# A change to a kernel

A Trainium2 kernel in Tile. Each change is traced through the code before it is run; then its result is given, and at the end why.

## The reference

~~~python
import jax, jax.numpy as jnp
from jax import lax
import numpy as np
D_MODEL = 1024
BATCH = 1
SEQ = 1024
DEPTH = 1
DEC_BATCH = 8
DEC_SEQ = 8
PAST_LEN = 8192
PAGE_SIZE = 128
N_META = 16
D_CONV = D_MODEL
D_POOL = D_MODEL
CONV_WIDTH = 31
POOL_WINDOWS = (2, 4, 8, 16)
N_POOL_GROUPS = len(POOL_WINDOWS)
POOL_GROUP = D_POOL // N_POOL_GROUPS
POOL_MAX = max(POOL_WINDOWS)
CONV_BUF = CONV_WIDTH - 1
POOL_BUF = POOL_MAX - 1
RMS_EPS = 1e-6
LN_EPS = 1e-5
SPLITS = (D_CONV, D_CONV, D_CONV, D_POOL, D_POOL, D_MODEL, D_MODEL)
D_IN = sum(SPLITS)
kernel_name = "gated_conformer_conv_multiscale_pool_decoder_step"
def rmsnorm(x, g):
    xf = x.astype(jnp.float32)
    y = xf * lax.rsqrt(jnp.mean(xf * xf, axis=-1, keepdims=True) + RMS_EPS)
    return (y * g.astype(jnp.float32)).astype(x.dtype)
def layernorm(x, g, b):
    xf = x.astype(jnp.float32)
    mu = jnp.mean(xf, axis=-1, keepdims=True)
    var = jnp.mean(jnp.square(xf - mu), axis=-1, keepdims=True)
    y = (xf - mu) * lax.rsqrt(var + LN_EPS)
    return (y * g.astype(jnp.float32) + b.astype(jnp.float32)).astype(x.dtype)
def causal_depthwise_conv(u, buf, w, b):
    ext = jnp.concatenate([buf.astype(u.dtype), u], axis=1)
    y = lax.conv_general_dilated(ext, w[:, None, :].astype(u.dtype), window_strides=(1,), padding='VALID',
                                 dimension_numbers=('NWC', 'WIO', 'NWC'), feature_group_count=u.shape[-1])
    return y + b.astype(u.dtype), ext[:, -CONV_BUF:]
def multiscale_pool(u, buf, start_pos):
    T = u.shape[1]
    ext = jnp.concatenate([buf.astype(u.dtype), u], axis=1)
    cs = jnp.cumsum(ext.astype(jnp.float32), axis=1)
    cs = jnp.pad(cs, ((0, 0), (1, 0), (0, 0)))
    hi = cs[:, POOL_BUF + 1:POOL_BUF + 1 + T]
    pos = start_pos + jnp.arange(T)
    outs = []
    for g, w in enumerate(POOL_WINDOWS):
        sl = slice(g * POOL_GROUP, (g + 1) * POOL_GROUP)
        lo = cs[:, POOL_BUF + 1 - w:POOL_BUF + 1 - w + T, sl]
        cnt = jnp.minimum(w, pos + 1).astype(jnp.float32)[None, :, None]
        outs.append((hi[..., sl] - lo) / cnt)
    mean = jnp.concatenate(outs, axis=-1)
    return (mean - u.astype(jnp.float32)).astype(u.dtype), ext[:, -POOL_BUF:]
def mixer_layer(x, buf_conv, buf_pool, start_pos, norm_g, w_in, conv_w, conv_b, ln_g, ln_b,
                w_conv_out, w_pool_mix, pool_scale, w_pool_out, w_out):
    h = rmsnorm(x, norm_g)
    z = jnp.einsum('btd,de->bte', h, w_in)
    idx = np.cumsum(SPLITS)[:-1].tolist()
    a_val, a_gate, a_silu, p_in, p_silu, g_a, g_b = jnp.split(z, idx, axis=-1)
    u = a_val * jax.nn.sigmoid(a_gate)
    c, new_conv = causal_depthwise_conv(u, buf_conv, conv_w, conv_b)
    c = jax.nn.silu(layernorm(c, ln_g, ln_b)) * jax.nn.silu(a_silu)
    br_a = jnp.einsum('btc,cd->btd', c, w_conv_out)
    pooled, new_pool = multiscale_pool(p_in, buf_pool, start_pos)
    B_, T_ = pooled.shape[:2]
    pg = pooled.reshape(B_, T_, N_POOL_GROUPS, POOL_GROUP)
    q = jnp.einsum('btgc,gce->btge', pg, w_pool_mix).reshape(B_, T_, D_POOL)
    q = q * pool_scale * jax.nn.silu(p_silu)
    br_b = jnp.einsum('btc,cd->btd', q, w_pool_out)
    merged = jax.nn.sigmoid(g_a) * br_a + jax.nn.sigmoid(g_b) * br_b
    return x + jnp.einsum('btd,de->bte', merged, w_out), new_conv, new_pool
def run_trunk(x, bufs_conv, bufs_pool, start_pos, norm_g, w_in, conv_w, conv_b, ln_g, ln_b,
              w_conv_out, w_pool_mix, pool_scale, w_pool_out, w_out, final_g):
    new_c, new_p = [], []
    for l in range(DEPTH):
        x, nc, npool = mixer_layer(x, bufs_conv[l], bufs_pool[l], start_pos, norm_g[l], w_in[l], conv_w[l],
                                   conv_b[l], ln_g[l], ln_b[l], w_conv_out[l], w_pool_mix[l], pool_scale[l],
                                   w_pool_out[l], w_out[l])
        new_c.append(nc)
        new_p.append(npool)
    return rmsnorm(x, final_g), jnp.stack(new_c), jnp.stack(new_p)
def setup_inputs(seed: int = 0) -> dict:
    key = jax.random.key(seed)
    ks = jax.random.split(key, 20)
    f32 = jnp.float32
    nrm = lambda k, s, sc: jax.random.normal(k, s, f32) * sc
    return {
        'x_prompt': nrm(ks[0], (BATCH, SEQ, D_MODEL), 1.0),
        'x_sample': nrm(ks[1], (DEC_BATCH, DEC_SEQ, D_MODEL), 1.0),
        'state_conv': nrm(ks[2], (DEPTH, DEC_BATCH, CONV_BUF, D_CONV), 0.5),
        'state_pool': nrm(ks[3], (DEPTH, DEC_BATCH, POOL_BUF, D_POOL), 1.0),
        'meta_tokens': nrm(ks[4], (N_META, D_MODEL), 1.0),
        'norm_g': 1.0 + nrm(ks[5], (DEPTH, D_MODEL), 0.1),
        'w_in': nrm(ks[6], (DEPTH, D_MODEL, D_IN), D_MODEL ** -0.5),
        'conv_w': nrm(ks[7], (DEPTH, CONV_WIDTH, D_CONV), CONV_WIDTH ** -0.5),
        'conv_b': nrm(ks[8], (DEPTH, D_CONV), 0.01),
        'ln_g': 1.0 + nrm(ks[9], (DEPTH, D_CONV), 0.1),
        'ln_b': nrm(ks[10], (DEPTH, D_CONV), 0.01),
        'w_conv_out': nrm(ks[11], (DEPTH, D_CONV, D_MODEL), D_CONV ** -0.5),
        'w_pool_mix': nrm(ks[12], (DEPTH, N_POOL_GROUPS, POOL_GROUP, POOL_GROUP), POOL_GROUP ** -0.5),
        'pool_scale': 1.0 + nrm(ks[13], (DEPTH, D_POOL), 0.1),
        'w_pool_out': nrm(ks[14], (DEPTH, D_POOL, D_MODEL), D_POOL ** -0.5),
        'w_out': nrm(ks[15], (DEPTH, D_MODEL, D_MODEL), D_MODEL ** -0.5),
        'final_g': 1.0 + nrm(ks[16], (D_MODEL,), 0.1),
    }
def reference(x_prompt, x_sample, state_conv, state_pool, meta_tokens, norm_g, w_in, conv_w, conv_b,
              ln_g, ln_b, w_conv_out, w_pool_mix, pool_scale, w_pool_out, w_out, final_g):
    B = x_prompt.shape[0]
    meta = jnp.broadcast_to(meta_tokens.astype(x_prompt.dtype)[None], (B, N_META, D_MODEL))
    xp = jnp.concatenate([meta, x_prompt], axis=1)
    zc = jnp.zeros((DEPTH, B, CONV_BUF, D_CONV), x_prompt.dtype)
    zp = jnp.zeros((DEPTH, B, POOL_BUF, D_POOL), x_prompt.dtype)
    yp, new_state_conv_prompt, new_state_pool_prompt = run_trunk(
        xp, zc, zp, 0, norm_g, w_in, conv_w, conv_b, ln_g, ln_b, w_conv_out, w_pool_mix,
        pool_scale, w_pool_out, w_out, final_g)
    y_prompt = yp[:, N_META:]
    y_sample, new_state_conv_sample, new_state_pool_sample = run_trunk(
        x_sample, state_conv, state_pool, PAST_LEN, norm_g, w_in, conv_w, conv_b, ln_g, ln_b,
        w_conv_out, w_pool_mix, pool_scale, w_pool_out, w_out, final_g)
    return (y_prompt, y_sample, new_state_conv_prompt, new_state_pool_prompt,
            new_state_conv_sample, new_state_pool_sample)
_drawn_inputs = setup_inputs
def setup_inputs(seed=0):
    import zlib
    import numpy as np
    out = dict(_drawn_inputs(seed))
    spreads = {}
    factors = {'conv_b': 8.0, 'ln_b': 30.904}
    for name, (base, spread) in spreads.items():
        noise = np.random.default_rng([zlib.crc32(name.encode()), seed]).standard_normal(out[name].shape)
        drawn = base * np.exp(spread * noise) if base else spread * noise
        out[name] = __import__('jax').numpy.asarray(drawn.astype(out[name].dtype))
    for name, factor in factors.items():
        out[name] = (out[name] * factor).astype(out[name].dtype)
    return out
~~~

## The kernel

This version passes the check below. Parts that the changes do not touch are left out, as marked.

~~~python
from collections import deque
from contextlib import ExitStack
import concourse.bass as bass
import concourse.tile as tile
from concourse import mybir
from concourse._compat import with_exitstack
F32 = mybir.dt.float32
F32R = mybir.dt.float32r
AF = mybir.ActivationFunctionType
ALU = mybir.AluOpType
AX = mybir.AxisListType
P = 128
D = 1024
NK = D // P
NQ = NK // 2
META = 16
SEQ = 1024
TP = META + SEQ
DB, DS = 8, 8
TS = DB * DS
TALL = TP + TS
N1 = TALL // 3
T2 = TALL - META
CW = 31
CB = CW - 1
PB = 15
HM, HP, HS = META // 2, SEQ // 2, TS // 2
HT = HM + HP + HS
H2 = HP + HS
UNITS1 = ((0, HT // 2), (HT // 2, HT))
UNITS2 = ((HM, HM + H2 // 2), (HM + H2 // 2, HT))
UNITS3 = ((0, H2 // 2), (H2 // 2, H2))
ES = CB + DS
PS = PB + DS
WINDOWS = (2, 4, 8, 16)
RMS_EPS = 1e-6
LN_EPS = 1e-5
NSLOT, NWS, NOP, NZ = 34, 10, 6, 11
WARM = 8
NX = 6
BLOCKS = "g0 v0 p6 p7 g1 v1"
ORDER = "g1 v1 g2 v2 g3 v3 q0 q1 q2 q3 b0 b1 b2 b3 a0 a1 a2 a3 s0 s1 s2 s3"
LEAD_LOAD, LEAD_SUM, LEAD_SPLIT = 8, 5, 4
T_PRODUCT = 3.0
ON_DVE = ("q4",)
def t_op(n):
    return 0.22 + n / 960
VG, GG, SG, PG, PSG, GAG, GBG = (8 * i for i in range(7))
OFF_NG, OFF_CB, OFF_LG, OFF_LB, OFF_PS, OFF_CW = 0, 8, 16, 24, 32, 40
NPAR = 40 + NK * CW
# ... lines 51 to 72 left out
):
    nc = tc.nc
    act, dve, pe, pool, sp = nc.scalar, nc.vector, nc.tensor, nc.gpsimd, nc.sync
    const = ctx.enter_context(tc.tile_pool(name="const", bufs=1))
    wp = ctx.enter_context(tc.tile_pool(name="wp", bufs=1))
    sl = ctx.enter_context(tc.tile_pool(name="sl", bufs=NSLOT))
    sm = ctx.enter_context(tc.tile_pool(name="sm", bufs=2))
    dram = ctx.enter_context(tc.tile_pool(name="dram", bufs=1, space=bass.MemoryType.DRAM))
    ps2 = ctx.enter_context(tc.tile_pool(name="ps2", bufs=4, space=bass.MemoryType.PSUM))
    def slot(name, shape=(T2,), dt=F32):
        return sl.tile([P, *shape], dt, tag="slot", name=name, bufs=NSLOT)
    def bank2(name):
        return ps2.tile([P, 2, 512], F32, tag="bank2", name=name, bufs=4)
    ctx.enter_context(tc.manual_schedule(engines={e.engine for e in (act, dve, pe, pool, sp)}))
    pv = const.tile([P, NPAR], F32, name="pv")
    ones32 = slot("ones32", (P,))
    ones = const.tile([P, P], F32R, name="ones")
    pool.memset(ones32, 1.0 / D)
    pool.tensor_copy(ones, ones32)
    def col(off, i):
        return pv[:, off + i : off + i + 1]
    def split(dst_h, dst_l, src):
        act.copy(dst_h, src)
        dve.tensor_tensor(dst_l, src, dst_h.bitcast(F32), ALU.subtract)
    def split_dma(dst_h, dst_l, src):
        act.copy(dst_h, src)
        act.mul(dst_l, dst_h.bitcast(F32), -1.0)
        pool.dma_start(out=dst_l, in_=src, accum_op=ALU.add)
    def half_raw(name):
        return wp.tile([P, NQ, P], F32, tag="ws", name=name, bufs=NWS)
    def op_tile(name, shape):
        return wp.tile([P, *shape], F32R, tag="wop", name=name, bufs=NOP)
    def half(name, n=HT, dt=F32):
        return wp.tile([P, n], dt, tag="z", name=name, bufs=NZ, padded_shape=[P, HT])
    def half2(name, n):
        return half(name, n).rearrange("p (a b) -> p a b", a=2)
    def v3(ap, n):
        return ap.rearrange("p (a b) -> p a b", b=n)
    def gemm(out, w, xs, units, ks, first, last):
        for k in ks:
            for i, (a, b) in enumerate(((0, 0), (0, 1), (1, 0))):
                for u, (lo, hi) in enumerate(units):
                    pe.matmul(
                        out[:, u, : hi - lo],
                        w(k, a),
                        xs(k, b)[:, lo:hi],
                        start=first and k == ks[0] and i == 0,
                        stop=last and k == ks[-1] and i == 2,
                        skip_group_check=True,
                    )
    due = []
    clock = {"pe": 0.0, "dve": 0.0, "step": 0}
    def defer(steps, run):
        due.append((clock["step"] + steps, run))
    def step(us):
        clock["step"] += 1
        clock["pe"] += us
        for x in [x for x in due if x[0] <= clock["step"]]:
            due.remove(x)
            x[1]()
    def refine(r, a, t):
        dve.tensor_tensor(t, r, r, ALU.mult)
        dve.scalar_tensor_tensor(t, t, -0.5, a, ALU.mult, ALU.mult)
        dve.scalar_tensor_tensor(r, t, 1.5, r, ALU.add, ALU.mult)
    def totals(s, n, name):
        return total_products(total_parts(s, n, name), n, name)
    def total_parts(s, n, name):
        hl = [slot(f"sum{x}_{name}", (2, n), F32R) for x in "hl"]
        split(hl[0], hl[1], s)
        return hl
# ... lines 143 to 156 left out
        act.activation(r, r, AF.Exp, scale=-0.5)
# ... lines 158 to 164 left out
    def scale_x(k, h, c):
        src = xs[k][:, h, c]
        hi, lo = xg[h][k][:, 0, c], xg[h][k][:, 1, c]
        act.mul(hi, src, col(OFF_NG, k))
        dve.scalar_tensor_tensor(lo, src, col(OFF_NG, k), hi.bitcast(F32), ALU.mult, ALU.subtract)
    warm = bank2("warm")
    for _ in range(WARM):
        pe.matmul(warm[:, 0, :P], ones32, ones32, start=True, stop=True)
    NF = 4
    d_raw = dram.tile([NK, P, 2, HT], F32, name="d_raw")
# ... lines 175 to 181 left out
    def raw_part(i, lo, hi):
        return w_raw[i][lo // NQ][:, lo % NQ : (hi - 1) % NQ + 1]
    def load_first(i, lo, hi):
        sp.dma_start(out=raw_part(i, lo, hi), in_=w_in[PG + i][:, lo:hi])
    def split_first(i, lo, hi):
        split(ws[i][0][:, lo:hi], ws[i][1][:, lo:hi], raw_part(i, lo, hi))
    def load_x(k, h, c):
        sp.dma_start(out=xs[k][:, h, c], in_=xT[k, :, h * HT + c.start : h * HT + c.stop])
# ... lines 190 to 204 left out
    def keep_raw(j, h, ps):
        z = half(f"rawp{j}{h}")
        act.copy(v3(z, HT // 2), ps[:, :, : HT // 2])
        act.dma_start(out=d_raw[j][:, h], in_=z)
    def plain(out, w, h, ks):
        gemm(
            out,
            lambda k, s: w[s][:, k],
            lambda k, s: xg[h][k][:, s],
            UNITS1,
            ks,
            ks[0] == 0,
            ks[-1] == NK - 1,
        )
# ... lines 219 to 237 left out
    def squares(ks):
        for k in ks:
            if k == 0:
                act.activation(xsum, xs[0], AF.Square)
            else:
                sq = slot(f"xsq{k}", (2, HT))
                act.activation(sq, xs[k], AF.Square)
                dve.tensor_tensor(xsum, xsum, sq, ALU.add)
# ... lines 246 to 249 left out
        ps = bank2(f"pp{i}0")
# ... lines 251 to 255 left out
    def plain1(i):
        outs[i] = bank2(f"pp{i}1")
        plain(outs[i], ws[i], 1, every)
    plain1(0)
# ... lines 260 to 262 left out
    hx = [[], []]
    def split_x(h, ks, how):
        for k in ks:
            t = slot(f"hx{h}{k}", (2, HT), F32R)
            how(t[:, 0], t[:, 1], xs[k][:, h])
            hx[h].append(t)
    def norm_x(ks):
        for k in ks:
            dve.scalar_tensor_tensor(xs[k], xs[k], col(OFF_NG, k), rms, ALU.mult, ALU.mult)
            split_x(0, (k,), split)
    plain1(1)
    keep_raw(1, 1, outs[1])
    plain1(2)
    norm_x((0,))
    keep_raw(2, 1, outs[2])
    norm_x((1, 2, 3))
    plain1(3)
    keep_raw(3, 1, outs[3])
# ... lines 281 to 283 left out
    norm_x((7,))
    split_x(1, (0, 1), split)
    plain1(5)
    keep_raw(5, 1, outs[5])
    split_x(1, (2, 3, 4, 5, 6, 7), split)
    todo = deque()
    def spend(n, count=1):
        clock["dve"] += count * t_op(n)
    def push(group, soon=False):
        todo.insert(1 if soon and todo else len(todo), deque(group))
    def fill(until=None):
        while todo and (until is None or clock["dve"] < until):
            if not todo[0]:
                todo.popleft()
                continue
            cost, run = todo[0].popleft()
            clock["dve"] += cost
            run()
    class Block:
        def __init__(self, src, name):
            self.name, self.src = name, src
        def load(self):
            self.raw = [half_raw(f"raw{b}_{self.name}") for b in range(2)]
            for b in range(2):
                sp.dma_start(out=self.raw[b], in_=self.src[:, b * NQ : (b + 1) * NQ])
        def split(self, how=split_dma):
            self.op = []
            for b in range(2):
                o = op_tile(f"w{b}_{self.name}", (2, NQ, P))
                how(o[:, 0], o[:, 1], self.raw[b])
                self.op.append(o)
        def __call__(self, k, s):
            return self.op[k // NQ][:, s, k % NQ]
    class Weights:
        def __init__(self, src, name):
            self.name = name
            a, b, c, d = (x[:, i * NQ : (i + 1) * NQ] for x in src for i in range(2))
            self.src = {"a": ("a", a), "q3": ("c", c), "q2": ("d", d), "b": ("b", b)}
            self.raw, self.op = {}, {}
        def load(self, what):
            if what in self.src:
                key, src = self.src[what]
                self.raw[key] = half_raw(f"{key}_{self.name}")
                sp.dma_start(out=self.raw[key], in_=src)
        def sum(self, what):
            sums = {"q3": (("q3", "a", "c"),), "q2": (("q1", "c", "d"), ("q2", "q1", "a")), "q4": (("q4", "q2", "b"),)}
            for key, x, y in sums.get(what, ()):
                self.raw[key] = half_raw(f"{key}_{self.name}")
                dve.tensor_tensor(self.raw[key], self.raw[x], self.raw[y], ALU.add)
                spend(512)
        def split(self, what):
            o = op_tile(f"wo{what}_{self.name}", (2, NQ, P))
            if what in ON_DVE:
                split(o[:, 0], o[:, 1], self.raw[what])
                spend(512)
            else:
                split_dma(o[:, 0], o[:, 1], self.raw[what])
            self.op[what] = o
    queue = []
    def prepare(t):
        for lead, f in (
            (LEAD_LOAD, Weights.load),
            (LEAD_SUM, Weights.sum),
            (LEAD_SPLIT, Weights.split),
        ):
            if 0 <= t + lead < len(queue):
                w, what = queue[t + lead]
                f(w, what)
    def product(out, w, t, units, first, last):
        prepare(clock["t"])
        gemm(out, lambda k, s: w[:, s, k], lambda k, s: t[k][:, s], units, tuple(range(NQ)), first, last)
        clock["t"] += 1
        step(T_PRODUCT)
    def seven(w, units, put):
        n = units[0][1] - units[0][0]
        name = w.name
        def product_of(out, what, t, first, last):
            product(out, w.op.pop(what), t_ops[t], units, first, last)
        def keep(what):
            z = half2(f"{what}_{name}", 2 * n)
            act.copy(z, x[:, :, :n])
            return z
        x = bank2(f"px_{name}")
        product_of(x, "a", "11", True, False)
        yield
        v = bank2(f"pv_{name}")
        product_of(v, "q3", "T3", True, False)
        yield
        y = bank2(f"py_{name}")
        act.copy(y[:, :, :n], x[:, :, :n])
        fill(clock["pe"])
        product_of(x, "q2", "T2", False, False)
        c2 = keep("c2")
        fill(clock["pe"])
        product_of(y, "b", "21", False, True)
        put(0, 0, y[:, :, :n])
        fill(clock["pe"])
        product_of(x, "q1", "T1", False, False)
        c4 = keep("c4")
        fill(clock["pe"])
        yield
        fill(clock["pe"] - t_op(2 * n))
        dve.scalar_tensor_tensor(c4, v[:, :, :n], -1.0, c4, ALU.mult, ALU.subtract)
        spend(2 * n)
        product_of(x, "q4", "22", False, True)
        put(0, 1, x[:, :, :n])
        yield
        fill(clock["pe"])
        product_of(v, "d", "T4", False, True)
        put(1, 1, c4)
        yield
        dve.scalar_tensor_tensor(c2, v[:, :, :n], -1.0, c2, ALU.mult, ALU.subtract)
        spend(2 * n)
        put(1, 0, c2)
        fill(clock["pe"])
    d_pool, d_q, d_sga, d_sgb, d_sa, d_c, d_tb = (
        dram.tile([NK, P, 2, H2], F32, name=f"d_{x}") for x in ("pool", "q", "sga", "sgb", "sa", "c", "tb")
    )
    st = ctx.enter_context(tc.tile_pool(name="st", bufs=2))
    def parts(z):
        return z[:, :HM], z[:, HM : HM + HP], z[:, HM + HP :]
    def parts4(z):
        return z[:, :HM], z[:, HM : HM + HP], v3(z[:, HM + HP :], DS)
    lraw = {}
    def pool_load(j):
        if j < NK:
            lraw[j] = [half(f"lraw{j}{h}") for h in range(2)]
            for h in range(2):
                sp.dma_start(out=lraw[j][h], in_=d_raw[j][:, h])
            lraw[j].append(st.tile([P, DB, PB], F32, tag="pst", name=f"pst{j}", bufs=3))
            sp.dma_start(out=lraw[j][2], in_=spool[j])
    def pool_work(j):
        w = WINDOWS[j // 2]
        cur = []
        def start():
            e = slot(f"pe{j}", (TP,))
            es = st.tile([P, DB, PS], F32, tag="pes", name=f"pes{j}", bufs=2)
            cur.extend((e, es, e, es))
            stage = lraw[j][2]
            for h in range(2):
                dst = (
                    e[:, h * HM : (h + 1) * HM],
                    e[:, META + h * HP : META + (h + 1) * HP],
                    es[:, h * DB // 2 : (h + 1) * DB // 2, PB:],
                )
                for o, r, f in zip(dst, parts4(lraw[j][h]), parts4(rms[:, h])):
                    if j < NX:
                        dve.tensor_tensor(o, r, f, ALU.mult)
                    else:
                        dve.tensor_copy(o, r)
            pool.tensor_copy(es[:, :, :PB], stage)
            pool.tensor_copy(stage, es[:, :, DS:])
            defer(2, lambda: sp.dma_start(out=o_pp[j], in_=e[:, TP - PB : TP]))
            defer(1, lambda: sp.dma_start(out=o_ps[j], in_=stage))
        def window(d):
            lo = 2 * d - 1
            s, ss = cur[2:]
            cur[2] = slot(f"pw{j}_{d}", (TP,))
            cur[3] = st.tile([P, DB, PS], F32, tag="pws", name=f"pws{j}_{d}")
            dve.tensor_tensor(cur[2][:, lo:], s[:, lo:], s[:, lo - d : TP - d], ALU.add)
            dve.tensor_tensor(cur[3][:, :, lo:], ss[:, :, lo:], ss[:, :, lo - d : PS - d], ALU.add)
        def last():
            e, es, s, ss = cur
            o = slot(f"pool{j}", (2, H2))
            dve.scalar_tensor_tensor(
                o[:, :, :HP], v3(s[:, META:], HP), 1.0 / w, v3(e[:, META:], HP), ALU.mult, ALU.subtract
            )
            for h in range(2):
                c = slice(h * DB // 2, (h + 1) * DB // 2)
                dve.scalar_tensor_tensor(
                    v3(o[:, h, HP:], DS), ss[:, c, PB:], 1.0 / w, es[:, c, PB:], ALU.mult, ALU.subtract
                )
            defer(1, lambda: sp.dma_start(out=d_pool[j], in_=o))
        work = [(0.0, lambda: pool_load(j + 1)), (2 * (t_op(HP) + 0.5), start)]
        d = 1
        while d < w:
            work.append((t_op(TP) + t_op(DB * PS), lambda d=d: window(d)))
            d *= 2
        work.append((t_op(SEQ) + t_op(TS), last))
        return work
    def flat(z):
        return z.rearrange("p a b -> p (a b)")
    def gate_pair(i, base, name, func, dst, keep=None, n=H2):
        def put(b, h, z):
            o = z
            if not b:
                o = half2(f"z{name}{i}{b}{h}", n)
            act.activation(o, z, func)
            if keep is None:
                act.dma_start(out=dst[2 * i + b][:, h], in_=flat(o))
            else:
                keep[2 * i + b, h] = flat(o)
        return [(w_in[base + 2 * i], w_in[base + 2 * i + 1], f"{name}{i}", UNITS2 if n == H2 else UNITS1, put)]
    glu_gate, pool_gate = {}, {}
    def value_pair(i):
        def put(b, h, z):
            glu(2 * i + b, h, glu_gate.pop((2 * i + b, h)), z)
            if (b, h) in ((0, 1), (1, 0)):
                Conv(2 * i + b)
        return [(w_in[VG + 2 * i], w_in[VG + 2 * i + 1], f"v{i}", UNITS1, put)]
    csum = []
    d_e = dram.tile([NK, P, CB + TP], F32, name="d_e")
    d_es = dram.tile([NK, P, DB, DS], F32, name="d_es")
    zeros = const.tile([P, CB], F32, name="zeros")
    pool.memset(zeros, 0.0)
    for i in range(NK):
        sp.dma_start(out=d_e[i][:, :CB], in_=zeros)
    class Conv:
        fetched, keep = [], False
        def __init__(self, i):
            self.i = i
            work = [(t_op(SEQ) if k else 0.75, lambda k=k: self.taps(k)) for k in range(CW)]
            work.insert(20, (0.0, self.join))
            work.insert(0, (0.0, self.sample_load))
            work += [(1.5, lambda b=b: self.sample(b)) for b in range(0, DB, 2)]
            push(work + [(0.0, self.store)])
            chunks.append(self)
            Conv.more()
        @staticmethod
        def more():
            for x in chunks:
                if len(Conv.fetched) < 2 and not hasattr(x, "e"):
                    Conv.fetched.append(x)
                    x.fetch()
        def fetch(self):
            i = self.i
            e = self.e = slot(f"ce{i}", (CB + TP,))
            sp.dma_start(out=e, in_=d_e[i])
            defer(3, lambda: sp.dma_start(out=o_cp[i], in_=e[:, TP : TP + CB]))
        def sample_load(self):
            i = self.i
            self.state = st.tile([P, DB, CB], F32, tag="cst", name=f"cst{i}", bufs=1)
            self.new = st.tile([P, DB, DS], F32, tag="csn", name=f"csn{i}", bufs=1)
            sp.dma_start(out=self.state, in_=sconv[i])
            sp.dma_start(out=self.new, in_=d_es[i])
        def join(self):
            i, state = self.i, self.state
            es = self.es = st.tile([P, DB, ES], F32, tag="ces", name=f"ces{i}", bufs=1)
            pool.tensor_copy(es[:, :, :CB], state)
            pool.tensor_copy(es[:, :, CB:], self.new)
            pool.tensor_copy(state, es[:, :, DS:])
            defer(1, lambda: sp.dma_start(out=o_cs[i], in_=state))
        def taps(self, k):
            i = self.i
            wk = col(OFF_CW, i * CW + k)
            s = v3(self.e[:, META + k : TP + k], HP)
            if k == 0:
                self.c = slot(f"c{i}", (2, H2))
            c = self.c[:, :, :HP]
            if k == 0:
                dve.tensor_scalar(c, s, wk, col(OFF_CB, i), ALU.mult, ALU.add)
            else:
                dve.scalar_tensor_tensor(c, s, wk, c, ALU.mult, ALU.add)
        def sample(self, b):
            i = self.i
            wk = pv[:, OFF_CW + i * CW : OFF_CW + (i + 1) * CW].unsqueeze(1).to_broadcast([P, DS, CW])
            tap = half(f"tap{i}{b}", 2 * DS * CW).rearrange("p (b t k) -> p b t k", b=2, t=DS)
            for b2 in range(2):
                src = self.es[:, b + b2, : DS + CW - 1]
                win = bass.AP(src.tensor, src.offset, [src.ap[0], [1, DS], [1, CW]])
                dve.tensor_tensor(tap[:, b2], win, wk, ALU.mult)
            cs = self.c[:, :, HP:]
            o = cs[:, b // 4, b % 4 * DS : (b % 4 + 2) * DS]
            dve.tensor_reduce(o, tap.rearrange("p b t k -> p (b t) k"), AX.X, ALU.add)
            if b == DB - 2:
                dve.tensor_scalar(cs, cs, col(OFF_CB, i), None, ALU.add)
        def store(self):
            Conv.fetched.remove(self)
            Conv.more()
            self.stored = not Conv.keep
            if self.stored:
                defer(2, self.put)
        def put(self):
            c = self.__dict__.pop("c")
            sp.dma_start(out=d_c[self.i], in_=c)
            if not csum:
                csum.append(dram.tile([P, 2, H2], F32, name="d_csum"))
                sp.dma_start(out=csum[0], in_=c)
            else:
                pool.dma_start(out=csum[0], in_=c, accum_op=ALU.add)
    chunks = []
    def glu(i, h, z, ps):
        dve.tensor_tensor(v3(z, HT // 2), ps, v3(z, HT // 2), ALU.mult)
        spend(HT)
        m, p, s = parts4(z)
        def out():
            lo = CB + META + h * HP
            sp.dma_start(out=d_e[i][:, lo : lo + HP], in_=p)
            sp.dma_start(out=d_e[i][:, CB + h * HM : CB + (h + 1) * HM], in_=m)
            sp.dma_start(out=d_es[i][:, h * DB // 2 : (h + 1) * DB // 2], in_=s)
        defer(1, out)
    sg = {}
    def put_block(kind, i, h, ps):
        if kind == "p":
            z = half(f"zp{i}{h}")
            act.copy(v3(z, HT // 2), ps)
            act.dma_start(out=d_raw[i][:, h], in_=z)
        elif kind == "g":
            sg[h] = half(f"zg{i}{h}")
            act.activation(v3(sg[h], HT // 2), ps, AF.Sigmoid)
        else:
            glu(i, h, sg.pop(h), ps)
    base = {"p": PG, "g": GG, "v": VG}
    blocks = [(b[0], int(b[1])) for b in BLOCKS.split()]
    ops = [Block(w_in[base[kind] + i], f"{kind}{i}") for kind, i in blocks]
    ops[0].load()
    ops[1].load()
    ops[0].split(split)
    t_ops = {"11": hx[0][:NQ], "21": hx[0][NQ:], "22": hx[1][NQ:]}
    def make_t(k, how):
        xa, xb = xs[k], xs[NQ + k]
        s3, s1, s2, s4 = (half(f"ts{i}{k}") for i in (3, 1, 2, 4))
        dve.tensor_tensor(s3, xb[:, 1], xa[:, 1], ALU.subtract)
        dve.tensor_tensor(s1, xa[:, 0], xa[:, 1], ALU.subtract)
        dve.scalar_tensor_tensor(s2, s1, -1.0, xb[:, 1], ALU.mult, ALU.subtract)
        dve.scalar_tensor_tensor(s4, s2, -1.0, xb[:, 0], ALU.mult, ALU.subtract)
        spend(HT, 4)
        for name, src in (("T3", s3), ("T2", s2), ("T1", s1), ("T4", s4)):
            t = slot(f"t{name}{k}", (2, HT), F32R)
            t_ops.setdefault(name, []).append(t)
            how(t[:, 0], t[:, 1], src)
    steps = {
        "g": lambda i: gate_pair(i, GG, "g", AF.Sigmoid, None, glu_gate, HT),
        "v": value_pair,
        "q": lambda i: gate_pair(i, PSG, "q", AF.Silu, None, pool_gate),
# ... lines 609 to 618 left out
    for n, (w, _) in enumerate(pairs):
# ... lines 620 to 622 left out
        queue += [(w, x) for x in ("q4", "d")]
    def of_half(t):
        return v3(t, H2 // 2)
    def fetch_half(src, h, name):
        t = half(f"{name}{h}", H2)
        sp.dma_start(out=t, in_=src[:, h])
        return t
    def gemm_half(name, w, xs, h, nk):
        ps = bank2(f"{name}{h}")
        gemm(ps, w, lambda k, s: xs[k][h][:, s], UNITS3, tuple(range(nk)), True, True)
        return ps[:, :, : H2 // 2]
    def operand(name, src, how):
        o = slot(name, (2, H2), F32R)
        how(o[:, 0], o[:, 1], src)
        return o
    class Mix:
        def __init__(self, g):
            self.g = g
            self.raw, self.x = {}, {}
        def load(self, h):
            for k in range(2):
                self.raw[k, h] = fetch_half(d_pool[2 * self.g + k], h, f"lp{2 * self.g + k}")
        def load_w(self):
            g = self.g
            self.wraw = half_raw(f"mraw{g}")
            sp.dma_start(out=self.wraw.rearrange("p k c -> p (k c)"), in_=w_mix[g].rearrange("p k c -> p (k c)"))
        def split_w(self):
            self.w = op_tile(f"m{self.g}", (2, 2, 2 * P))
            split(self.w[:, 0], self.w[:, 1], self.wraw.rearrange("p (k a) c -> p k (a c)", k=2))
            spend(512)
            del self.wraw
        def split(self, h):
            for k in range(2):
                self.x[k, h] = operand(f"px{2 * self.g + k}{h}", self.raw.pop((k, h)), split)
                spend(H2)
        def part(self, h, i):
            j = 2 * self.g + i
            ps = gemm_half(
                f"pmix{j}",
                lambda k, s: self.w[:, s, k, i * P : (i + 1) * P],
                [{h: self.x[k, h]} for k in range(2)],
                h,
                2,
            )
            step(1.5)
            return j, h, ps
        def gate(self, j, h, ps):
            z = pool_gate.pop((j, h))
            dve.scalar_tensor_tensor(of_half(z), ps, col(OFF_PS, j), of_half(z), ALU.mult, ALU.mult)
            spend(H2)
            defer(1, lambda: sp.dma_start(out=d_q[j][:, h], in_=z))
    po = [Block(w_po[d], f"po{d}") for d in range(NK)]
    co = [Block(w_co[d], f"co{d}") for d in range(NK)]
    pool_load(0)
    for j in range(NX):
        push(pool_work(j))
    for n, (kind, i) in enumerate(blocks):
        left = len(blocks) - n
        if n + 2 < len(blocks):
            ops[n + 2].load()
        if n + 1 < len(blocks):
            ops[n + 1].split(split)
            spend(512, 2)
        if left in (3, 2):
            make_t(3 - left, split_dma)
        if left == 1:
            for t in range(-LEAD_LOAD, -LEAD_SPLIT):
                prepare(t)
        for h in (0, 1) if left > 1 else (1, 0):
            ps = bank2(f"p{kind}{i}{h}")
            gemm(ps, ops[n], lambda k, s: hx[h][k][:, s], UNITS1, every, True, True)
            put_block(kind, i, h, ps[:, :, : HT // 2])
            step(2 * T_PRODUCT)
            if left == 1:
                for t in (-4, -3) if h else (-2, -1):
                    prepare(t)
                if h:
                    make_t(2, split)
                    make_t(3, split)
            if left > 1:
                fill(clock["pe"])
        if kind == "p":
            push(pool_work(i), soon=False)
        if kind == "v":
            Conv(i)
    clock["t"] = 0
    names = ORDER.split()
    first_q = names.index("q0")
    q, qraw = [], {}
    def load_q(j):
        qraw[j] = [fetch_half(d_q[j], h, f"lq{j}") for h in range(2)]
    def split_q(j):
        q.append([operand(f"q{j}{h}", z, split) for h, z in enumerate(qraw.pop(j))])
        spend(H2, 2)
    cur = pairs[0][1]
    next(cur), next(cur)
    after = iter(())
    mix = None
    for n in range(len(pairs)):
        nxt = pairs[n + 1][1] if n + 1 < len(pairs) else iter(())
        if mix:
            mix.split(0)
            mix.split_w()
            mix.load(1)
        if n + 1 == len(pairs):
            for j, t in enumerate((1, 1, 2, 2, 3, 4, 5, 5)):
                if j > 1:
                    defer(t - 2, lambda j=j: load_q(j)) if t > 2 else load_q(j)
                defer(t, lambda j=j: split_q(j))
            defer(1, po[0].load)
            defer(3, po[1].load)
            defer(5, lambda: po[0].split(split))
        next(after, None)
# ... lines 736 to 745 left out
        if 0 <= n - first_q < 4:
            coming = Mix(n - first_q)
            coming.load(0)
            coming.load_w()
        else:
            coming = None
        if n + 2 == len(pairs):
            load_q(0)
            load_q(1)
        next(cur)
        tail = mix.part(1, 1) if mix else None
        next(nxt, None)
        if tail:
            mix.gate(*tail)
        mix = coming
        after, cur = cur, nxt
    next(after, None)
    Conv.keep = True
    conv, cx, lsa, norm = {}, [], {}, {}
    def load_sa(i):
        if i < NK:
            lsa[i] = [fetch_half(d_sa[i], h, f"lsa{i}") for h in range(2)]
    def load_conv(lo, hi):
        for i in range(lo, hi):
            if getattr(chunks[i], "stored", False):
                conv[i] = slot(f"lc{i}", (2, H2))
                sp.dma_start(out=conv[i], in_=d_c[i])
    def load_sum():
        norm["sum"] = slot("lcsum", (2, H2))
        sp.dma_start(out=norm["sum"], in_=csum[0])
    def sum_rest(i):
        if not chunks[i].stored:
            conv[i] = chunks[i].c
            dve.tensor_tensor(norm["sum"], norm["sum"], conv[i], ALU.add)
    def begin_totals(key, name, work):
        parts_ = total_parts(norm[key], H2, name)
        def run():
            norm[name] = total_products(parts_, H2, name)
            push(work)
        defer(1, run)
    def centre(i):
        if i < NK:
            dve.tensor_tensor(conv[i], conv[i], norm["mean"], ALU.subtract)
            norm[i] = slot("vsum" if i == 0 else f"csq{i}", (2, H2))
            act.activation(norm[i], conv[i], AF.Square)
        if i > 1:
            dve.tensor_tensor(norm[0], norm[0], norm.pop(i - 1), ALU.add)
    def root():
        norm["rstd"] = inv_root(norm["var"], H2, LN_EPS, "c")
        load_sa(0)
        load_sa(1)
    def branch_a(i):
        load_sa(i + 2)
        cx.append([])
        dve.tensor_tensor(conv[i], conv[i], norm["rstd"], ALU.mult)
        act.activation(conv[i], conv[i], AF.Silu, bias=col(OFF_LB, i), scale=col(OFF_LG, i))
        for h in range(2):
            dve.tensor_tensor(conv[i][:, h], conv[i][:, h], lsa[i][h], ALU.mult)
            cx[i].append(operand(f"cx{i}{h}", conv[i][:, h], split))
    finish_a = [(5.0, root)] + [(5.2, lambda i=i: branch_a(i)) for i in range(NK)]
    squares_ = [(2.7, lambda i=i: centre(i)) for i in range(NK + 1)]
    squares_.append((1.3, lambda: begin_totals(0, "var", finish_a)))
    push([(1.3, lambda i=i: sum_rest(i)) for i in range(NK)] + [(1.3, lambda: begin_totals("sum", "mean", squares_))])
    for d in range(NK):
        (po + co)[d + 2].load()
        lb = [fetch_half(d_sgb[d], h, f"lb{d}") for h in range(2)]
        (po + co)[d + 1].split(split)
        spend(512, 2)
        for h in range(2):
            ps = gemm_half(f"ppo{d}", po[d], q, h, NK)
            dve.tensor_tensor(of_half(lb[h]), ps, of_half(lb[h]), ALU.mult)
            spend(H2)
            defer(1, lambda d=d, h=h, z=lb[h]: sp.dma_start(out=d_tb[d][:, h], in_=z))
            step(2 * T_PRODUCT)
            if d == 0:
                load_conv(h * 4, h * 4 + 4)
                if h:
                    load_sum()
            else:
                fill(clock["pe"])
    while todo or due:
        fill()
        step(0.0)
    mx = []
    wo = {}
    ltb, lga = {}, {}
    def load_merge(d):
        ltb[d] = [fetch_half(d_tb[d], h, f"ltb{d}") for h in range(2)]
        lga[d] = [fetch_half(d_sga[d], h, f"lga{d}") for h in range(2)]
    def load_wo(k, tiles):
        wo[k] = []
        for n in range(2):
            raw = half_raw(f"rawo{k}{n}").rearrange("p a b -> p (a b)")
            sp.dma_start(out=raw, in_=w_out[k][:, n * 512 : (n + 1) * 512])
            t = tiles(n)
            split(t[0], t[1], raw)
            wo[k].append(t)
    def wo_op(k):
        def tiles(n):
            o = op_tile(f"wo{k}{n}", (2, 512))
            return o[:, 0], o[:, 1]
        return tiles
    def wo_slot(k):
        def tiles(n):
            o = slot(f"wo{k}{n}", (2, 512), F32R)
            return o[:, 0], o[:, 1]
        return tiles
    def wo_ws(k):
        def tiles(n):
            return [
                wp.tile([P, 512], F32R, tag="ws", name=f"wo{k}{n}{s}", bufs=NWS) for s in "hl"
            ]
        return tiles
    load_merge(0)
    for d in range(NK):
        if d + 1 < NK:
            load_merge(d + 1)
        if d + 2 < NK:
            co[d + 2].load()
        if d + 1 < NK:
            co[d + 1].split(split)
        if d == 6:
            load_wo(0, wo_ws(0))
        if d == 7:
            load_wo(1, wo_op(1))
        mx.append([])
        for h in range(2):
            ps = gemm_half(f"pco{d}", co[d], cx, h, NK)
            ga = lga[d][h]
            dve.tensor_tensor(of_half(ga), ps, of_half(ga), ALU.mult)
            dve.tensor_tensor(ga, ga, ltb[d][h], ALU.add)
            mx[d].append(operand(f"mx{d}{h}", ga, split))
            step(6.0)
            if d == 7 and h == 0:
                for k in range(2, 6):
                    load_wo(k, wo_slot(k))
    for k in range(6, NK):
        load_wo(k, wo_slot(k))
    fgb = slot("fgb", (D,))
    sp.dma_start(out=fgb, in_=fg.to_broadcast([P, D]))
    def finish(xr, halves_, dst, name):
        s4 = sm.tile([P, 5], F32, tag="s4", name=f"s4_{name}")
# ... lines 888 to 890 left out
        for ns, add in halves_:
# ... lines 892 to 902 left out
        for ns, _ in halves_:
# ... lines 904 to 917 left out
    def prompt_tile(i, parts_):
        lo = i % 4 * P
        xr = slot(f"xr{i}", (D,))
        sp.dma_start(out=xr, in_=xres[i * P : i * P + P])
        h, l = (lambda k, s=s: mx[k][i // 4][:, s, lo : lo + P] for s in range(2))
        def part(ns):
            def add():
                ps = bank2(f"pwo{i}_{ns[0]}")
                project(ps, ((h, 0), (h, 1), (l, 0)), ns)
                c = slice(ns[0] * 512, ns[-1] * 512 + 512)
                dve.tensor_tensor(v3(xr[:, c], 512), ps[:, : len(ns)], v3(xr[:, c], 512), ALU.add)
            return ns, add
# ... lines 930 to 936 left out
    def sample_tile():
        xr = slot("xrs", (D,))
        sp.dma_start(out=xr[:TS], in_=xres[SEQ:])
        low = slot("low", (D,))
        hl = lambda k: both[:, k * P : (k + 1) * P]
        def add():
            ps = bank2("pwos")
            project(ps, ((hl, 0), (hl, 1)), range(2))
            act.copy(v3(low[:TS], 512), ps[TS:])
            dve.tensor_tensor(v3(xr[:TS], 512), ps[:TS], v3(xr[:TS], 512), ALU.add)
            dve.tensor_tensor(xr[:TS], xr[:TS], low[:TS], ALU.add)
# ... lines 948 to 952 left out
_INS = ["xT", "xres", "sconv", "spool", "par", "fg", "idn", "w_in", "w_co", "w_mix", "w_po", "w_out"]
_OUTS = [(SEQ, D), (TS, D), (NK, P, CB), (NK, P, PB), (NK, P, DB, CB), (NK, P, DB, PB)]
def kernel(**inputs):
# ... lines 956 to 958 left out
    g = {k: np.asarray(v) for k, v in inputs.items()}
    def blocks(w):
        return np.ascontiguousarray(w.reshape(NK, P, -1, P).transpose(2, 1, 0, 3))
    def cols(v):
        return v.reshape(NK, P).T
# ... lines 964 to 1001 left out
    for name in _INS:
        a = data[name]
        arrays[f"in_{name}"] = a
        args.append(nc.dram_tensor(f"in_{name}", a.shape, mybir.dt.from_np(a.dtype), kind="ExternalInput").ap())
    for i, shape in enumerate(_OUTS):
        args.append(nc.dram_tensor(f"out_{i}", shape, F32, kind="ExternalOutput").ap())
# ... lines 1008 to 1020 left out
~~~

## The check

Each version is built for the chip and then run in the instruction-level simulator with its race detector on. The run must end, and the outputs must be finite and agree with the reference within bounds. A version can fail by a data race, a semaphore race, a deadlock, NaN or inf, wrong values, a read of memory that it has not written, or a refusal by the build. The simulator fills memory that was never written with NaN and refuses most reads of bytes that still belong to an earlier tile. Tile gives a tile its slot at its first write; tiles of one tag take their slots in the order in which the code first writes them, while other ready work may be reordered; a deadlock over slots is found when the kernel is built.

## Change 1, to the kernel above

~~~diff
--- before.py
+++ after.py
@@ -41,7 +41,7 @@
 BLOCKS = "g0 v0 p6 p7 g1 v1"
 ORDER = "g1 v1 g2 v2 g3 v3 q0 q1 q2 q3 b0 b1 b2 b3 a0 a1 a2 a3 s0 s1 s2 s3"
 LEAD_LOAD, LEAD_SUM, LEAD_SPLIT = 8, 5, 4
-T_PRODUCT = 3.0
+T_PRODUCT, LAG = 3.0, 1.5
 ON_DVE = ("q4",)
 def t_op(n):
     return 0.22 + n / 960
@@ -266,11 +266,32 @@
             t = slot(f"hx{h}{k}", (2, HT), F32R)
             how(t[:, 0], t[:, 1], xs[k][:, h])
             hx[h].append(t)
+    class Block:
+        def __init__(self, src, name):
+            self.name, self.src = name, src
+        def load(self):
+            self.raw = [half_raw(f"raw{b}_{self.name}") for b in range(2)]
+            for b in range(2):
+                sp.dma_start(out=self.raw[b], in_=self.src[:, b * NQ : (b + 1) * NQ])
+        def split(self, how=split_dma):
+            self.op = []
+            for b in range(2):
+                o = op_tile(f"w{b}_{self.name}", (2, NQ, P))
+                how(o[:, 0], o[:, 1], self.raw[b])
+                self.op.append(o)
+        def __call__(self, k, s):
+            return self.op[k // NQ][:, s, k % NQ]
+    base = {"p": PG, "g": GG, "v": VG}
+    blocks = [(b[0], int(b[1])) for b in BLOCKS.split()]
+    ops = [Block(w_in[base[kind] + i], f"{kind}{i}") for kind, i in blocks]
     def norm_x(ks):
         for k in ks:
             dve.scalar_tensor_tensor(xs[k], xs[k], col(OFF_NG, k), rms, ALU.mult, ALU.mult)
             split_x(0, (k,), split)
     plain1(1)
+    ops[0].load()
+    ops[0].split(split)
+    ops[1].load()
     keep_raw(1, 1, outs[1])
     plain1(2)
     norm_x((0,))
@@ -292,28 +313,13 @@
     def push(group, soon=False):
         todo.insert(1 if soon and todo else len(todo), deque(group))
     def fill(until=None):
-        while todo and (until is None or clock["dve"] < until):
+        while todo and (until is None or clock["dve"] < until + LAG):
             if not todo[0]:
                 todo.popleft()
                 continue
             cost, run = todo[0].popleft()
             clock["dve"] += cost
             run()
-    class Block:
-        def __init__(self, src, name):
-            self.name, self.src = name, src
-        def load(self):
-            self.raw = [half_raw(f"raw{b}_{self.name}") for b in range(2)]
-            for b in range(2):
-                sp.dma_start(out=self.raw[b], in_=self.src[:, b * NQ : (b + 1) * NQ])
-        def split(self, how=split_dma):
-            self.op = []
-            for b in range(2):
-                o = op_tile(f"w{b}_{self.name}", (2, NQ, P))
-                how(o[:, 0], o[:, 1], self.raw[b])
-                self.op.append(o)
-        def __call__(self, k, s):
-            return self.op[k // NQ][:, s, k % NQ]
     class Weights:
         def __init__(self, src, name):
             self.name = name
@@ -371,13 +377,14 @@
         yield
         y = bank2(f"py_{name}")
         act.copy(y[:, :, :n], x[:, :, :n])
+        yield
         fill(clock["pe"])
         product_of(x, "q2", "T2", False, False)
         c2 = keep("c2")
         fill(clock["pe"])
         product_of(y, "b", "21", False, True)
+        fill(clock["pe"])
         put(0, 0, y[:, :, :n])
-        fill(clock["pe"])
         product_of(x, "q1", "T1", False, False)
         c4 = keep("c4")
         fill(clock["pe"])
@@ -386,12 +393,13 @@
         dve.scalar_tensor_tensor(c4, v[:, :, :n], -1.0, c4, ALU.mult, ALU.subtract)
         spend(2 * n)
         product_of(x, "q4", "22", False, True)
+        fill(clock["pe"])
         put(0, 1, x[:, :, :n])
         yield
-        fill(clock["pe"])
         product_of(v, "d", "T4", False, True)
         put(1, 1, c4)
         yield
+        fill(clock["pe"] - T_PRODUCT)
         dve.scalar_tensor_tensor(c2, v[:, :, :n], -1.0, c2, ALU.mult, ALU.subtract)
         spend(2 * n)
         put(1, 0, c2)
@@ -479,7 +487,7 @@
         def put(b, h, z):
             glu(2 * i + b, h, glu_gate.pop((2 * i + b, h)), z)
             if (b, h) in ((0, 1), (1, 0)):
-                Conv(2 * i + b)
+                defer(1, lambda: Conv(2 * i + b))
         return [(w_in[VG + 2 * i], w_in[VG + 2 * i + 1], f"v{i}", UNITS1, put)]
     csum = []
     d_e = dram.tile([NK, P, CB + TP], F32, name="d_e")
@@ -492,9 +500,9 @@
         fetched, keep = [], False
         def __init__(self, i):
             self.i = i
-            work = [(t_op(SEQ) if k else 0.75, lambda k=k: self.taps(k)) for k in range(CW)]
+            work = [(t_op(SEQ), lambda k=k: self.taps(k)) for k in range(1, CW)]
             work.insert(20, (0.0, self.join))
-            work.insert(0, (0.0, self.sample_load))
+            work.insert(0, (0.0, self.begin))
             work += [(1.5, lambda b=b: self.sample(b)) for b in range(0, DB, 2)]
             push(work + [(0.0, self.store)])
             chunks.append(self)
@@ -510,6 +518,13 @@
             e = self.e = slot(f"ce{i}", (CB + TP,))
             sp.dma_start(out=e, in_=d_e[i])
             defer(3, lambda: sp.dma_start(out=o_cp[i], in_=e[:, TP : TP + CB]))
+        def begin(self):
+            i = self.i
+            if hasattr(self, "c") or not hasattr(self, "e"):
+                return
+            self.c = slot(f"c{i}", (2, H2))
+            s = v3(self.e[:, META : TP], HP)
+            act.activation(self.c[:, :, :HP], s, AF.Identity, bias=col(OFF_CB, i), scale=col(OFF_CW, i * CW))
         def sample_load(self):
             i = self.i
             self.state = st.tile([P, DB, CB], F32, tag="cst", name=f"cst{i}", bufs=1)
@@ -527,15 +542,14 @@
             i = self.i
             wk = col(OFF_CW, i * CW + k)
             s = v3(self.e[:, META + k : TP + k], HP)
-            if k == 0:
-                self.c = slot(f"c{i}", (2, H2))
             c = self.c[:, :, :HP]
-            if k == 0:
-                dve.tensor_scalar(c, s, wk, col(OFF_CB, i), ALU.mult, ALU.add)
-            else:
-                dve.scalar_tensor_tensor(c, s, wk, c, ALU.mult, ALU.add)
+            dve.scalar_tensor_tensor(c, s, wk, c, ALU.mult, ALU.add)
+            if k == 1:
+                self.sample_load()
         def sample(self, b):
             i = self.i
+            if b == 0 and self is not chunks[-1]:
+                chunks[chunks.index(self) + 1].begin()
             wk = pv[:, OFF_CW + i * CW : OFF_CW + (i + 1) * CW].unsqueeze(1).to_broadcast([P, DS, CW])
             tap = half(f"tap{i}{b}", 2 * DS * CW).rearrange("p (b t k) -> p b t k", b=2, t=DS)
             for b2 in range(2):
@@ -583,12 +597,6 @@
             act.activation(v3(sg[h], HT // 2), ps, AF.Sigmoid)
         else:
             glu(i, h, sg.pop(h), ps)
-    base = {"p": PG, "g": GG, "v": VG}
-    blocks = [(b[0], int(b[1])) for b in BLOCKS.split()]
-    ops = [Block(w_in[base[kind] + i], f"{kind}{i}") for kind, i in blocks]
-    ops[0].load()
-    ops[1].load()
-    ops[0].split(split)
     t_ops = {"11": hx[0][:NQ], "21": hx[0][NQ:], "22": hx[1][NQ:]}
     def make_t(k, how):
         xa, xb = xs[k], xs[NQ + k]
@@ -668,6 +676,7 @@
             return j, h, ps
         def gate(self, j, h, ps):
             z = pool_gate.pop((j, h))
+            fill(clock["pe"])
             dve.scalar_tensor_tensor(of_half(z), ps, col(OFF_PS, j), of_half(z), ALU.mult, ALU.mult)
             spend(H2)
             defer(1, lambda: sp.dma_start(out=d_q[j][:, h], in_=z))
@@ -691,8 +700,10 @@
         for h in (0, 1) if left > 1 else (1, 0):
             ps = bank2(f"p{kind}{i}{h}")
             gemm(ps, ops[n], lambda k, s: hx[h][k][:, s], UNITS1, every, True, True)
+            step(2 * T_PRODUCT)
+            if kind == "v":
+                fill(clock["pe"])
             put_block(kind, i, h, ps[:, :, : HT // 2])
-            step(2 * T_PRODUCT)
             if left == 1:
                 for t in (-4, -3) if h else (-2, -1):
                     prepare(t)
@@ -704,7 +715,7 @@
         if kind == "p":
             push(pool_work(i), soon=False)
         if kind == "v":
-            Conv(i)
+            defer(1, lambda i=i: Conv(i))
     clock["t"] = 0
     names = ORDER.split()
     first_q = names.index("q0")
@@ -715,7 +726,7 @@
         q.append([operand(f"q{j}{h}", z, split) for h, z in enumerate(qraw.pop(j))])
         spend(H2, 2)
     cur = pairs[0][1]
-    next(cur), next(cur)
+    next(cur), next(cur), next(cur)
     after = iter(())
     mix = None
     for n in range(len(pairs)):
@@ -757,6 +768,7 @@
         next(nxt, None)
         if tail:
             mix.gate(*tail)
+        next(nxt, None)
         mix = coming
         after, cur = cur, nxt
     next(after, None)
@@ -801,28 +813,35 @@
         act.activation(conv[i], conv[i], AF.Silu, bias=col(OFF_LB, i), scale=col(OFF_LG, i))
         for h in range(2):
             dve.tensor_tensor(conv[i][:, h], conv[i][:, h], lsa[i][h], ALU.mult)
-            cx[i].append(operand(f"cx{i}{h}", conv[i][:, h], split))
+            cx[i].append(operand(f"cx{i}{h}", conv[i][:, h], split_dma if i in (1, 3, 5) else split))
     finish_a = [(5.0, root)] + [(5.2, lambda i=i: branch_a(i)) for i in range(NK)]
     squares_ = [(2.7, lambda i=i: centre(i)) for i in range(NK + 1)]
     squares_.append((1.3, lambda: begin_totals(0, "var", finish_a)))
     push([(1.3, lambda i=i: sum_rest(i)) for i in range(NK)] + [(1.3, lambda: begin_totals("sum", "mean", squares_))])
+    lb = {}
+    def load_lb(d):
+        if d < NK:
+            lb[d] = [fetch_half(d_sgb[d], h, f"lb{d}") for h in range(2)]
+    load_lb(0)
     for d in range(NK):
         (po + co)[d + 2].load()
-        lb = [fetch_half(d_sgb[d], h, f"lb{d}") for h in range(2)]
-        (po + co)[d + 1].split(split)
-        spend(512, 2)
+        load_lb(d + 1)
+        (po + co)[d + 1].split(split_dma)
         for h in range(2):
             ps = gemm_half(f"ppo{d}", po[d], q, h, NK)
-            dve.tensor_tensor(of_half(lb[h]), ps, of_half(lb[h]), ALU.mult)
+            step(2 * T_PRODUCT)
+            if d < 2:
+                load_conv(d * 4 + h * 2, d * 4 + h * 2 + 2)
+            if d == 2 and h == 0:
+                load_sum()
+            if d == 7 and h == 0:
+                co[1].split(split_dma)
+            if d > 0:
+                fill(clock["pe"])
+            z = lb[d][h]
+            dve.tensor_tensor(of_half(z), ps, of_half(z), ALU.mult)
             spend(H2)
-            defer(1, lambda d=d, h=h, z=lb[h]: sp.dma_start(out=d_tb[d][:, h], in_=z))
-            step(2 * T_PRODUCT)
-            if d == 0:
-                load_conv(h * 4, h * 4 + 4)
-                if h:
-                    load_sum()
-            else:
-                fill(clock["pe"])
+            defer(1, lambda d=d, h=h, z=z: sp.dma_start(out=d_tb[d][:, h], in_=z))
     while todo or due:
         fill()
         step(0.0)
@@ -862,15 +881,23 @@
             load_merge(d + 1)
         if d + 2 < NK:
             co[d + 2].load()
-        if d + 1 < NK:
+        if 0 < d < NK - 1:
             co[d + 1].split(split)
         if d == 6:
             load_wo(0, wo_ws(0))
         if d == 7:
             load_wo(1, wo_op(1))
         mx.append([])
+        if d == 0:
+            early = {(d, h): bank2(f"pco{d}{h}") for d in range(2) for h in range(2)}
+            for k in range(NK):
+                for (d_, h), ps in early.items():
+                    gemm(ps, co[d_], lambda k, s: cx[k][h][:, s], UNITS3, (k,), k == 0, k == NK - 1)
         for h in range(2):
-            ps = gemm_half(f"pco{d}", co[d], cx, h, NK)
+            if d < 2:
+                ps = early[d, h][:, :, : H2 // 2]
+            else:
+                ps = gemm_half(f"pco{d}", co[d], cx, h, NK)
             ga = lga[d][h]
             dve.tensor_tensor(of_half(ga), ps, of_half(ga), ALU.mult)
             dve.tensor_tensor(ga, ga, ltb[d][h], ALU.add)
~~~

### Trace

1. The hunks, in order.
- `LAG = 1.5` added; `fill` runs until `until + LAG`.
- `Block`, `base`, `blocks`, `ops` move up. `ops[0].load()`, `ops[0].split(split)`, `ops[1].load()` now follow `plain1(1)`: four tiles of tag "ws" (NWS=10), two of tag "wop" (NOP=6).
- `seven`: one more `yield` after the copy into `y`; `fill` calls move ahead of the `put` calls. Tag "bank2", 4 slots.
- `Conv(...)` deferred one step in `value_pair` and in the block loop.
- `Conv`: tap 0 becomes `begin` on ScalarE; `sample_load` moves to tap 1; `sample(0)` calls the next chunk's `begin`.
- `Mix.gate` gains a `fill`.
- Block loop: `step` and `fill` precede `put_block`.
- One more `next` before and inside the pair loop.
- `branch_a`: `split_dma` for i in 1, 3, 5.
- po loop: `load_lb` prefetch (tag "z"), `split_dma` for weights, `load_conv`, `load_sum` moved, `co[1].split` at d=7.
- co loop: four `early` bank2 tiles for d=0,1.

2. Early Block work. `plain` reads `w[s][:, k]` from `ws[i]`, six sets (i=0..5), each with hi and lo of NK×P floats. Their allocation (in lines 175–181) is left out. If they are "wop" or "slot" tiles, the two new "wop" tiles are written after `plain1(1)`, when the operands of i=0 and i=1 have had their last printed read. The placement fits two sets just freed. `w_raw[i][lo // NQ]` has the shape of `half_raw`; with `NF = 4`, the raw tiles are likely consumed by `split_first` before this point. The tags cannot be counted from the printed lines, so a slot deadlock here stays possible and unproven.

3. `glu` writes `d_e` through `defer(1, out)`; `fetch` reads `d_e[i]`. In the old code `put_block` came before `step`, so `out` was traced before `Conv(i)`. Now `step` comes first. Block v0, h=1: `glu` appends `out` due at s+1, then `defer(1, Conv(i))` also due s+1. `step` runs due items in list order: `out`, then `Conv`. The h=0 `out` ran at the h=1 step. The fetch follows both writes.

4. Last block v1 (left=1, order h=1,0): `out` and `Conv(1)` wait for the first `step` in `seven`, again in that order. `next(cur)` runs `product`, which steps. Closed by list order.

5. `value_pair`: put(0,0), later put(0,1), then `Conv(2i)` deferred; put(1,1), put(1,0), then `Conv(2i+1)`. How did the old code, calling `Conv` at once with `out` still deferred, pass? `Conv.more` fetches only with fewer than 2 fetched, so the fetch came later. The new order is stricter: `out` precedes `Conv` in `due`. The lambda closes over `i` and `b`, which are parameters, so the values are fixed per call.

6. `begin`. It returns when `e` is absent. Can the queued `begin` run without `e`? Groups run in `todo` order; chunk n's group reaches the head after chunk n−1's `store`, which calls `Conv.more()`, and `__init__` also calls it. So `e` exists and `c` is made. The early call from `sample(0)` sets `c`; the queued call then returns on `hasattr(self, "c")`. `put` pops `c` only after `store`. The slice `e[:, META:TP]` is 1024 wide, as `taps(0)` had. `Identity` with scale `w0` and bias `conv_b` gives w0·s+b; the Trainium skill, page "ScalarE: Activation LUTs", gives per-partition scale and bias as one fp32 multiply-add and a budget of 1 ULP for identity. Sample columns `HP:` are still written by `sample`.

7. `join` position: the list holds k=1..30, so index 20 lies after tap 20, and `sample_load` at tap 1 precedes it. Tag "cst" has 1 slot; the previous `state` is last read by the `o_cs` DMA deferred 1 step after `join`. Between that join and the next tap 1 lie 10 taps (about 12.9) and 4 samples (6.0) of modelled time, against 3 to 6 per step, so a step intervenes.

8. `seven` banks. `x`, `v`, `y` are now all written before the next yield-out. At the added `next(nxt)`, `nxt` holds x, v, y, and `cur` still holds `v` until its last segment (`c2` from `v`), run by `next(after, None)`. That is 4 tiles. `tail`'s psum is released by `mix.gate(*tail)`, traced before the copy into `y`. Count: cur.v, nxt.x, nxt.v, tail = 4; gate frees one; `y` takes it. This assumes cur.x was freed by put(0,1) earlier, which lines 736–745 (left out) would settle. Yields went from 5 to 6, and each generator gains exactly one `next`, so the count matches. `y` is seeded by ScalarE and accumulated with `start=False`; written-bits depend on the bank having been matmul-written over those columns. The Trainium skill, page "PSUM — Partial Sum Buffer", says a `first_mm` clears bits over the bank and writes set them by column. Does the rotation change which bank `y` gets? The allocation order of bank2 tiles could shift by the tail. Prior users write 276 columns (UNITS1) or 272 (H2//2). Pairs with n=276 (g, v) all come before any 272-wide user; later pairs need 272. Either predecessor covers it.

9. po loop. Tag "z" (11): `lb[d]`, `lb[d+1]` and a pending store give up to 6, plus `lsa` (up to 6 late) and taps. `branch_a(i)` loads `lsa[i+2]`: i, i+1, i+2 give 6. At h=0: `lb[d-1][1]` is stored at the step before `fill`, so 4 lb + 6 lsa = 10. At `load_lb(d+1)`: lb[d-1][1] pending, lb[d] 2, new 2, lsa 4 between items = 9. Within 11.

10. `load_conv` and `load_sum`. `norm["sum"]` is set at d=2, h=0, before that `fill`. Can `sum_rest(0)` run in the d=1 fills? Only if the remaining conv groups are drained. `Conv.keep` and the moved `load_sum` imply a backlog; the clock total cannot be formed from the printed lines. A chunk stored before `keep` has its `put` due within 2 steps, well before d=2, and before `load_conv` of chunks 4–7 at d=1. A late-stored chunk among 0–1 is not plausible.

11. "wop" (6): at d=7, h=0, after the step: po[7] (2), co[0] (2), co[1] (2) = 6; po[6] was released. `co[1].load()` ran at d=7 via `(po+co)[9]`. In the co loop d=0 loads co[2] and skips the split; d=1 splits co[2]; co[0], co[1] were read wholly in the `early` gemms. Every co[d] is split before use.

12. `early`: four tiles, all 4 slots, each a separate bank pair; `start` at k=0 only, `stop` at k=7. The two units go to banks 0 and 1 of each tile. The lambda's `h` is used within the same iteration. Earlier psum tiles were read before the co loop. `split_dma` into F32R with accumulate runs on the GpSimd queue, the only one allowing it; `conv[i][:, h]` is SBUF and contiguous.

13. No printed line yields a certain fault. The open risks, by order met: a slot deadlock from the early "ws"/"wop" tiles (step 2) or the full bank2 ring (step 8), then `sum_rest` before `load_sum`. The riskiest new access is the `d_e` fetch, closed by `defer(1, lambda i=i: Conv(i))` queued behind `out`. The version is expected to pass.

Verdict before the run: it passes the check (chance of passing: 57 in 100).

### Result

The version passed the check. It also gave the right result on a Trainium2 chip.

## Why change 1 passed

A near version produced NaN or inf:

~~~text
NonfiniteError: d_e_990 has 66560 nan elements, 48.598130841121495%
~~~

From that version to this one:

~~~diff
--- before.py
+++ after.py
@@ -488,5 +488,5 @@
             glu(2 * i + b, h, glu_gate.pop((2 * i + b, h)), z)
             if (b, h) in ((0, 1), (1, 0)):
-                Conv(2 * i + b)
+                defer(1, lambda: Conv(2 * i + b))
         return [(w_in[VG + 2 * i], w_in[VG + 2 * i + 1], f"v{i}", UNITS1, put)]
     csum = []
@@ -716,5 +716,5 @@
             push(pool_work(i), soon=False)
         if kind == "v":
-            Conv(i)
+            defer(1, lambda i=i: Conv(i))
     clock["t"] = 0
     names = ORDER.split()
~~~

The weak place is `Conv.fetch`, `sp.dma_start(out=e, in_=d_e[i])`, which needs both halves written by `glu`'s `defer(1, out)`. The rule comes from the code: a write deferred with `defer(1, ...)` is traced only at the next `step`, due items run in list order, and dependencies follow trace order.

The passing kernel ran `step` after `put_block`, so `out` preceded `Conv(i)`. The change puts `step` first. With a bare `Conv(i)`, block v0 finds `Conv.fetched` empty and fetches while the h=1 `out` is pending. `defer(1, lambda i=i: Conv(i))` queues the fetch behind `out`.

The message fits: 66560 = 128 × 520, and 520 = `HP + HM`, one half's writes; 520 of `CB + TP` = 1070 columns is 48.6%. The chunk is not named; likely chunk 0, the first fetched. On a chip that fetch would read unwritten DRAM (not run).

The bare `Conv(2 * i + b)` in `value_pair` also stands in the passing kernel, likely protected by `len(Conv.fetched) < 2` delaying the fetch past a `step`. Its `defer` removes that reliance; no run of a version lacking only that `defer` is shown.

The trace in hindsight. Step 3 decided it: `out` precedes the deferred `Conv` in `due`, the order the near version lacked.

False: step 7, "3 to 6 per step"; `Mix.part` calls `step(1.5)` and the drain loop `step(0.0)`. Step 9, "give up to 6"; `lb` peaks at 5 (one pending, two current, two new), as its own total of 9 uses.

Steps 2 and 8 rested on left-out lines. Step 5's account of the old code and step 10's backlog before `load_sum` were guesses. The result settles the "ws"/"wop" and bank2 slot doubts and the order of `sum_rest` after `load_sum`: the version built, passed, and was right on a chip.

To carry over. When a change moves `step` ahead of a call that writes DRAM through `defer`, find each reader traced directly afterwards and check that it is queued behind the pending write in `due`.
